# A change to a kernel

A Trainium2 kernel in raw Bass for eight cores. Each change is traced through the code before it is run; then its result is given, and at the end why.

## The inputs

From the reference program:

~~~python
D_MODEL = 1024
BATCH = 32
SEQ = 256
DEPTH = 4
DEC_BATCH = 2
DEC_SEQ = 2048
PAST_LEN = 256
GRID_W = 64
N_HEADS = 8
HEAD_DIM = 64
ATTN_WIDTH = N_HEADS * HEAD_DIM
CONV_WIDTH = D_MODEL // 2
CONV_K = 3
D_FF = 4 * D_MODEL
WIN_R = 8
WIN_C = 16
Q_BLOCK = 128
IN_COLS = 3 * ATTN_WIDTH + 3 * CONV_WIDTH + 2 * D_MODEL
SPLIT_POINTS = (ATTN_WIDTH, 2 * ATTN_WIDTH, 3 * ATTN_WIDTH,
                3 * ATTN_WIDTH + CONV_WIDTH, 3 * ATTN_WIDTH + 2 * CONV_WIDTH,
                3 * ATTN_WIDTH + 3 * CONV_WIDTH, 3 * ATTN_WIDTH + 3 * CONV_WIDTH + D_MODEL)
SCALE = HEAD_DIM ** -0.5
ALPHA = (2.0 * DEPTH) ** 0.25
BETA = (8.0 * DEPTH) ** -0.25
LN_EPS = 1e-5
def setup_inputs(seed: int = 0) -> dict:
    key = jax.random.key(seed)
    ks = jax.random.split(key, 32)
    n = jax.random.normal
    f32 = jnp.float32
    d = D_MODEL
    return {
        'x_prompt': n(ks[0], (BATCH, SEQ, d), f32),
        'x_sample': n(ks[1], (DEC_BATCH, DEC_SEQ, d), f32),
        'cache_k': n(ks[2], (DEC_BATCH, DEPTH, N_HEADS, PAST_LEN, HEAD_DIM), f32),
        'cache_v': n(ks[3], (DEC_BATCH, DEPTH, N_HEADS, PAST_LEN, HEAD_DIM), f32),
        'c': n(ks[4], (DEC_BATCH, d), f32),
        'c_ctx': n(ks[5], (d,), f32),
        'w_mod': n(ks[6], (DEPTH, d, 6 * d), f32) * (0.5 * d ** -0.5),
        'b_mod': n(ks[7], (DEPTH, 6 * d), f32) * 0.01,
        'w_in': n(ks[8], (DEPTH, d, IN_COLS), f32) * d ** -0.5,
        'rpb': n(ks[9], (DEPTH, N_HEADS, 2 * WIN_R - 1, 2 * WIN_C - 1), f32) * 0.5,
        'conv_w': n(ks[10], (DEPTH, CONV_K, CONV_WIDTH), f32) * CONV_K ** -0.5,
        'conv_b': n(ks[11], (DEPTH, CONV_WIDTH), f32) * 0.01,
        'w_attn_proj': n(ks[12], (DEPTH, ATTN_WIDTH, d), f32) * ATTN_WIDTH ** -0.5,
        'w_conv_proj': n(ks[13], (DEPTH, CONV_WIDTH, d), f32) * CONV_WIDTH ** -0.5,
        'w_o': n(ks[14], (DEPTH, d, d), f32) * (BETA * d ** -0.5),
        'ln1_g': 1.0 + 0.01 * n(ks[15], (DEPTH, d), f32),
        'ln1_b': 0.01 * n(ks[16], (DEPTH, d), f32),
        'w1': n(ks[17], (DEPTH, d, D_FF), f32) * d ** -0.5,
        'b1': 0.01 * n(ks[18], (DEPTH, D_FF), f32),
        'w2': n(ks[19], (DEPTH, D_FF, d), f32) * (BETA * D_FF ** -0.5),
        'b2': 0.01 * n(ks[20], (DEPTH, d), f32),
        'ln2_g': 1.0 + 0.01 * n(ks[21], (DEPTH, d), f32),
        'ln2_b': 0.01 * n(ks[22], (DEPTH, d), f32),
    }
~~~

## The kernel

This version passes the check below. Parts that the changes do not touch are left out, as marked.

~~~python
import numpy as np
from contextlib import ExitStack
import concourse.bass as bass
import concourse.mybir as mybir
from concourse.bass_utils import run_bass_kernel_spmd
F32 = mybir.dt.float32
BF16 = mybir.dt.bfloat16
AF = mybir.ActivationFunctionType
ALU = mybir.AluOpType
D = 1024
DEPTH = 4
H = 8
HD = 64
DFF = 4096
INC = 5120
SCALE = HD ** -0.5
ALPHA = (2.0 * DEPTH) ** 0.25
LN_EPS = 1e-5
EPS_P = LN_EPS / (ALPHA * ALPHA)
NEG = -30000.0
NCORES = 8
NKV = 2176
NFULL = 1984
NOUT = 1792
TS = (256, 768, 1280, 0, 1792)
TN = (512, 512, 512, 256, 192)
XOFF = (0, 4096, 8192, 12288, 14336)
ZW = 2032
EZ = 1806
TOP_ROWS = 18
JW = {0: (0, 2), 1: (0, 4), 2: (0, 6), 3: (0, 8), 4: (0, 8), 5: (2, 8), 6: (4, 8), 7: (6, 8)}
TO = {3: 0, 4: 8, 0: 16, 2: 18, 1: 24, 6: 28, 7: 32, 5: 34}
TO_EDGE = {4: 40, 5: 48}
NBLK = 56
QBLK = 14
UNITS = ("A0", "A1", "A2", "A3", "A4", "A5", "U0", "U1", "U2", "U3", "G0", "G1", "G2", "G3", "G4", "G5", "G6", "B0", "B1", "M0", "M1", "M2")
UNITS_OF = {"k": ("A0", "A1"), "v": ("A4", "A2"), "q": ("A3", "A5"), "u": ("A0", "A1"), "cg": ("A4", "A2"),
# ... lines 38 to 40 left out
MOD_UNITS = {1: ("M1", "M2", "G6", "M0"), 2: ("M0", "M1", "G6", "M2"), 3: ("M1", "M2", "G6", "M0")}
MOD_AT = (8, 4, 4, 4)
LOADS_AT = ((3, 5, 11, 13), (5, 7, 13, 15), (5, 7, 13, 15), (5, 7, 13, 15))
W2_UNITS = (("A3", "A5", "U0", "U1"), ("G2", "G3", "G4", "G5"))
NPB, NPT, NSC = 5, 6, 6
DVE_TILES = (2, 3)
SEMS = (("pe_out", "act_out", "dve_out", "pool_out", "const_in", "kv_x_in", "kctx_in", "vctx_in", "mask0", "mask1", "y_out")
        + tuple(f"x_in{t}" for t in range(5)) + tuple(f"spill{t}" for t in range(4))
        + tuple(f"stage{k}" for k in range(NSC)) + tuple("w_" + u for u in UNITS))
CO = {}
# ... lines 51 to 55 left out
NCONST = _at
class Counts:
    def __init__(self, sems, table):
        self.sems, self.table = sems, table
        self.reached, self.events = {}, {}
    def sig(self, sem, *names, by=1):
        self.reached[sem] = self.reached.get(sem, 0) + by
        for n in names:
            self.events[n] = (sem, self.reached[sem])
        return self.sems[sem], by
    def at(self, *name):
        if self.table is None:
            return self.sems["pe_out"], 1
        sem, value = self.table[name]
        return self.sems[sem], value
class Ring:
    def __init__(self, n):
        self.n, self.order, self.place = n, [], {}
    def take(self, *name):
        self.place[name] = len(self.order)
        self.order.append(name)
    def slot(self, *name):
        return self.place[name] % self.n
    def before(self, *name):
        k = self.place[name] - self.n
        return self.order[k] if k >= 0 else None
class Places:
    def __init__(self):
        self.last, self.had, self.where = {}, {}, {}
        self.turn = 0
    def take(self, places, *name):
        self.where[name] = tuple(places)
        self.had[name] = [self.last[p] for p in places if p in self.last]
        for p in places:
            self.last[p] = name
    def rotate(self, *name):
        self.take((self.turn % 7,), *name)
        self.turn += 1
def full_tiles(l):
    return (0, 1, 2, 3, 4) if l == 0 else (0, 1, 2, 3)
def kv_tiles(l):
    return ((0, 512), (1, 512), (2, 512), (3, 256)) + (((4, 384),) if l == 0 else ((4, 256),) if l == 1 else ())
def z_tiles(l):
    return ((0, 512), (1, 512), (2, 512), (3, 256)) + (((4, 224),) if l == 0 else ((4, 32),) if l == 1 else ())
# ... lines 100 to 153 left out
def mlp_items(l):
    return [(g, t) for g in range(4) for t in full_tiles(l)]
def norm_blocks(nt):
    blocks = [("wo", n) for n in range(1, nt)] + [("w1", 0), ("w1", 1)]
    for k in range(nt - 1):
        blocks += [("w2", k), ("w1", k + 2)]
    return dict(zip(blocks, [(j, 4 * h) for j in range(nt) for h in range(2)]))
def norm_chunks(nt, block, c):
    half = norm_blocks(nt).get(block)
    first = 4 if block == ("wo", 1) else 0
    return [(half[0], half[1] + c - first)] if half and first <= c < first + 4 else []
def mod_halves(l, k):
    j = k - MOD_AT[l]
    return (j // 2, j % 2) if l + 1 < DEPTH and 0 <= j < 24 else None
def plan():
    bank, unit = Places(), Places()
    R = {"p": Ring(NPB), "pt": Ring(NPT), "sc": Ring(NSC)}
# ... lines 171 to 174 left out
    def use(l, w):
        for kh, u in enumerate(UNITS_OF[w]):
            unit.take((u,), w, l, kh)
    def sums(l, which, t):
        bank.rotate("sum", l, which, t)
        bank.rotate("sq", l, which, t)
    def scratch(l, which, t):
        for n in ("mean", "rstd", "nmr"):
            R["sc"].take(n, l, which, t)
    def kv(l, t, n, norm):
        for i in range(4):
            bank.rotate("k", l, t, i)
            if t < 4:
                R["sc"].take("k", l, t, i)
        if norm is not None:
            sums(l - 1, 2, norm)
            scratch(l - 1, 2, norm)
        for i in range(n // 128):
            bank.rotate("v", l, t, i)
            if t < 4:
                R["sc"].take("v", l, t, i)
    for l in range(DEPTH):
        tiles = full_tiles(l)
# ... lines 198 to 259 left out
        def w1(g, t, norm=None):
            for fc in range(8):
                if norm is not None and fc == 4:
                    sums(l, 1, norm)
                    scratch(l, 1, norm)
                bank.rotate("w1", l, g, t, fc)
                R["pt"].take("w1", l, g, t, fc)
# ... lines 267 to 276 left out
        def mod_half(k):
            m = mod_halves(l, k)
            if m:
                unit.take((MOD_UNITS[l + 1][(2 * m[0] + m[1]) % 4],), "mod", l + 1, *m)
                if m[1] == 0:
                    bank.take((7,), "mod", l + 1, m[0])
# ... lines 283 to 297 left out
def emit(table):
    nc = bass.Bass("TRN2", target_bir_lowering=False)
    def din(name, shape, dt=F32):
        return nc.dram_tensor(name, list(shape), dt, kind="ExternalInput").ap()
    def dout(name, shape):
        return nc.dram_tensor(name, list(shape), F32, kind="ExternalOutput").ap()
# ... lines 304 to 319 left out
    xs_d = [nc.dram_tensor(f"xs{t}", [128, 8 * TN[t]], F32).ap() for t in range(4)]
    es = ExitStack()
    def sb(name, shape, dt):
        return es.enter_context(nc.sbuf_tensor(name, list(shape), dt))
    X = sb("X", [128, 15872], F32)
    HM = sb("HM", [128, 8, NKV], BF16)
    GK = sb("GK", [128, 14336], BF16)
    ZB = sb("ZB", [128, 8192], BF16)
    QB = sb("QB", [128, 8192], BF16)
    RING = [sb(f"RG{i}", [128, 2048], BF16) for i in range(6)]
    SCR = sb("SCR", [128, NSC * 512], F32)
    PT = [sb(f"PT{i}", [128, 512], BF16) for i in range(NPT)]
    KCX = sb("KCX", [128, 4, 256], BF16)
    VCX = sb("VCX", [128, 1536], BF16)
    MODV = sb("MODV", [128, 2, 48, 2], F32)
    DER = sb("DER", [128, 7, 2, 8], F32)
    CST = sb("CST", [128, NCONST], F32)
    ONES = sb("ONES", [128, 128], BF16)
    SCB = sb("SCB", [128, 8, 2], BF16)
    EPSC = sb("EPSC", [128, 1], F32)
    PS = [es.enter_context(nc.psum_tensor(f"PS{i}", [128, 1024], F32)) for i in range(4)]
    sems = {n: es.enter_context(nc.semaphore("s_" + n)) for n in SEMS}
    XB = X[:, :].bitcast(BF16)
    SC = [SCR[:, 512 * i:512 * (i + 1)] for i in range(NSC)]
    MS = [X[:, 896 * i:896 * (i + 1)] for i in range(2)]
    EM = [XB[:, at_:at_ + 7168].rearrange("p (h f) -> p h f", h=2) for at_ in (3584, 24576)]
    V = XB[:, 10752:10752 + 13056].rearrange("p (c h f) -> p c h f", c=17, h=4)
    KT = GK[:, 0:8704].rearrange("p (h t) -> p h t", h=4)
    PB = [GK[:, 8704 + 1024 * i:8704 + 1024 * (i + 1)].rearrange("p (e n) -> p e n", e=2) for i in range(NPB)]
    GA = GK[:, :].rearrange("p (c t) -> p c t", c=8)
    GE = VCX[:, :].rearrange("p (c t) -> p c t", c=8)
    VCX4 = VCX[:, :].rearrange("p (c h f) -> p c h f", c=2, h=4)
    Z = ZB[:, 0:4 * ZW].rearrange("p (c w) -> p c w", c=4)
    HID = [ZB[:, 4096 * i:4096 * (i + 1)].rearrange("p (c n) -> p c n", c=8) for i in range(2)]
    QA = QB[:, 0:4 * NFULL].rearrange("p (h t) -> p h t", h=4)
    YS2 = QB[:, 0:4096].rearrange("p (c n) -> p c n", c=8)
    XK = QB[:, 0:3072].bitcast(F32).rearrange("p (c n) -> p c n", c=8)
    PLACE = {f"A{i}": RING[i][:, :] for i in range(6)}
# ... lines 358 to 361 left out
    C = Counts(sems, table)
    sig, at = C.sig, C.at
    bank, unit, R = plan()
    def ps(*name):
        b = bank.where[name][0]
        return PS[b // 2][:, (b % 2) * 512:(b % 2) * 512 + 512]
    def wunit(*name):
        return PLACE[unit.where[name][0]].rearrange("p (k n) -> p k n", k=4)
    def wsem(*name):
        return "w_" + unit.where[name][0]
    pt = lambda *n: PT[R["pt"].slot(*n)]
    sc = lambda *n: SC[R["sc"].slot(*n)]
# ... lines 374 to 379 left out
    WIN_COLS = {"q": 0, "k": 512, "v": 1024, "u": 1536, "bg": 2048, "cg": 2560, "ga0": 3072, "ga1": 3584, "gc0": 4096, "gc1": 4608}
    def vslot(chunk):
        return (chunk - 2) % 17
    def zview(cc, t, shift, n=None):
        if t == 4:
            return Z[:, cc, EZ + shift:EZ + shift + (n or 192)]
        if t == 3:
            return Z[:, cc, shift:shift + 256]
        b = 258 * (1 + 2 * t)
        return Z[:, cc, b:b + 516].rearrange("p (s w) -> p s w", w=258)[:, :, shift:shift + 256]
    def like_z(ap, t):
        return ap.rearrange("p (s w) -> p s w", w=256) if t < 3 else ap
    def tensor_program(e):
        def claim(*name):
            for freed in bank.had[name]:
                e.wait_ge(*at("psg_read", *freed))
        def group(name, n, halves, lhs, rhs, part=None, chunks=None):
            if not part:
                claim(*name)
            nk = 4 * len(halves)
            for kc in range(nk) if part is None else range(4 * part, 4 * part + 4):
                w = wunit(*halves[kc // 4])[:, kc % 4, :]
                if chunks:
                    e.wait_ge(*at(*chunks, kc))
                mm = e.matmul(ps(*name)[:, 0:n], lhsT=lhs(w, kc), rhs=rhs(w, kc), start=(kc == 0), stop=(kc == nk - 1))
            return mm
        def loaded(*halves):
            for w in halves:
                e.wait_ge(*at("w", *w))
        def mod_half_group(l, g, half):
            if half == 0:
                for kh in range(2):
                    e.wait_ge(*at("w", "mod", l, g, kh))
                claim("mod", l, g)
            for fl in (2 * half, 2 * half + 1):
                for kc in range(8):
                    mm = e.matmul(ps("mod", l, g)[:, 2 * fl:2 * fl + 2],
                                  lhsT=wunit("mod", l, g, kc // 4)[:, kc % 4, fl * 128:(fl + 1) * 128], rhs=SCB[:, kc, :],
                                  start=(kc == 0), stop=(kc == 7))
            if half:
                mm.then_inc(*sig("pe_out", ("w_read", "mod", l, g, 0), ("w_read", "mod", l, g, 1), ("psg", "mod", l, g)))
# ... lines 421 to 439 left out
        def q_group(l, hp, t, last):
            wq = [("q", l, 0), ("q", l, 1)]
            if hp == 0 and t == 0:
                loaded(*wq)
            mm = group(("q", l, hp, t), TN[t], wq, lambda w, kc: w[:, hp * 128:(hp + 1) * 128], lambda w, kc: HM[:, kc, tok(t)])
            mm.then_inc(*sig("pe_out", ("psg", "q", l, hp, t), *([("w_read",) + w for w in wq] if last else [])))
        def z_group(kind, l, cc, t, n, half, first, last):
            wz = [(kind, l, 0), (kind, l, 1)]
            if first:
                loaded(*wz)
            mm = group((kind, l, cc, t), n, wz, lambda w, kc: w[:, cc * 128:(cc + 1) * 128], lambda w, kc: HM[:, kc, tok(t, n)],
                       half)
            if half:
                mm.then_inc(*sig("pe_out", ("psg", kind, l, cc, t), *([("w_read",) + w for w in wz] if last else [])))
# ... lines 454 to 540 left out
        def wo(l, t, last, norm):
            ww = [[("wo", l, ch * 2 + kh) for kh in range(2)] for ch in range(2)]
            if t == 0:
                loaded(*ww[0], *ww[1])
            e.wait_ge(*at("g1", l, t, 7))
            for oc in range(8):
                if norm is not None and oc == (2 if norm == 0 else 4):
                    ln_sums(l, 1, norm)
                mm = group(("wo", l, t, oc), TN[t], ww[oc // 4], lambda w, kc: w[:, (oc % 4) * 128:(oc % 4) * 128 + 128],
                           lambda w, kc: g1v(t, kc))
                mm.then_inc(*sig("pe_out", ("psg", "wo", l, t, oc), *([("wo", l, t)] if oc == 7 else []),
                                 *([("w_read",) + w for w in ww[0] + ww[1]] if last and oc == 7 else [])))
        def ln_sums(l, which, t):
            n = TN[t]
            claim("sum", l, which, t)
            claim("sq", l, which, t)
            for c in range(8):
                e.wait_ge(*at("ys", l, which, t, c))
                ys = YS2[:, c, 0:n] if which == 2 else g1v(t, c)
                e.matmul(ps("sum", l, which, t)[:, 0:n], lhsT=ONES[:, :], rhs=HM[:, c, tok(t)], start=(c == 0), stop=(c == 7))
                mm = e.matmul(ps("sq", l, which, t)[:, 0:n], lhsT=ONES[:, :], rhs=ys, start=(c == 0), stop=(c == 7))
            mm.then_inc(*sig("pe_out", ("psg", "sum", l, which, t), ("psg", "sq", l, which, t)))
        def w1(l, g, t, last, norm=None):
            ww = [[("w1", l, g, ch * 2 + kh) for kh in range(2)] for ch in range(2)]
            if t == 0:
                loaded(*ww[0], *ww[1])
            for fc in range(8):
                if norm is not None and fc == 4:
                    ln_sums(l, 1, norm)
                mm = group(("w1", l, g, t, fc), TN[t], ww[fc // 4], lambda w, kc: w[:, (fc % 4) * 128:(fc % 4) * 128 + 128],
                           lambda w, kc: HM[:, kc, tok(t)], chunks=("h2", l, t) if g == 0 and fc == 0 else None)
                mm.then_inc(*sig("pe_out", ("psg", "w1", l, g, t, fc),
                                 *([("w_read",) + w for w in ww[0] + ww[1]] if last and fc == 7 else [])))
        def w2(l, g, t, k, last, norm):
            ww = [[("w2", l, g, ch * 2 + kh) for kh in range(2)] for ch in range(2)]
            if t == 0:
                loaded(*ww[0], *ww[1])
            e.wait_ge(*at("ff", l, g, t, 7))
            for oc in range(8):
                if norm is not None and oc == 4:
                    ln_sums(l, 2, norm)
                mm = group(("w2", l, g, t, oc), TN[t], ww[oc // 4], lambda w, kc: w[:, (oc % 4) * 128:(oc % 4) * 128 + 128],
                           lambda w, kc: HID[k % 2][:, kc, 0:TN[t]])
                mm.then_inc(*sig("pe_out", ("psg", "w2", l, g, t, oc), *([("ff_read", l, k)] if oc == 7 else []),
                                 *([("w_read",) + w for w in ww[0] + ww[1]] if last and oc == 7 else [])))
        def mod_half(l, k):
            m = mod_halves(l, k)
            if m:
                mod_half_group(l + 1, *m)
# ... lines 590 to 615 left out
    def scalar_program(e):
        def staged(name, n):
            freed = R["sc"].before(*name)
            if freed:
                if freed[0] in "kv":
                    e.wait_ge(*at("stg_out", *freed))
                else:
                    e.wait_ge(*at("sc_read", *freed))
            e.activation(out=sc(*name)[:, 0:n], in_=ps(*name)[:, 0:n], func=AF.Identity).then_inc(
                *sig("act_out", ("stg",) + name))
        def k_evict(l, t, i, n):
            name = ("k", l, t, i)
            e.wait_ge(*at("psg", *name))
            if t < 4:
                staged(name, n)
            e.activation(out=KT[:, i, tok(t, n)], in_=ps(*name)[:, 0:n], func=AF.Identity).then_inc(
                *sig("act_out", ("psg_read",) + name, ("k_in", l, "act")))
        def v_evict(l, t, i):
            name = ("v", l, t, i)
            e.wait_ge(*at("psg", *name))
            if t < 4:
                staged(name, 512)
            if (t, i) in ((0, 0), (1, 3)):
                x = 1 if t == 0 else 2
                e.wait_ge(*(at("spill", l - 1, x) if l else at("h", 0, x)))
            e.activation(out=V[:, vslot(TS[t] // 128 + i), :, :].rearrange("p h (s f) -> p h s f", s=3)[:, :, 0:3:2, :],
                         in_=ps(*name).rearrange("p (h s f) -> p h s f", h=4, s=2), func=AF.Identity).then_inc(
                *sig("act_out", ("psg_read",) + name, ("v_in", l, "act")))
        def load_em(l, hp, n):
# ... lines 645 to 652 left out
            if n == 0 and hp >= 2:
                e.wait_ge(*at("em_read", l, hp - 2))
            e.activation(out=EM[hp % 2][:, h, qt * QBLK * 64:(qt + 1) * QBLK * 64], in_=MS[n % 2], func=AF.Exp).then_inc(
                *sig("act_out", ("ms_read",) + k, ("em", l, hp)))
        def attention(l):
# ... lines 658 to 660 left out
            for hp in range(0, 4, 2):
                for n, t in enumerate(tiles):
                    e.wait_ge(*at("psg", "q", l, hp, t))
                    e.activation(out=QA[:, hp, tok(t)], in_=ps("q", l, hp, t)[:, 0:TN[t]], func=AF.Identity).then_inc(
                        *sig("act_out", ("q", l, hp, t), ("psg_read", "q", l, hp, t)))
                    if hp == 2 and n < 4:
                        load_em(l, 1, n)
            starts = [b for b in range(nb) if steps[b][5] and steps[b][1] == 0] + [nb]
            for b in range(nb + 3):
                if b >= 3 and steps[b - 3][6]:
# ... lines 671 to 673 left out
                    if freed[0] in "kv":
                        e.wait_ge(*at("stg_out", *freed))
                    else:
                        e.wait_ge(*at("sc_read", *freed))
                    rd = sc("rden", l, hp, t)
                    e.wait_ge(*at("psg", "acc", l, hp, t))
                    e.activation(out=rd[:, 0:n], in_=ps("acc", l, hp, t, 1)[:, 0:n], func=AF.Ln).then_inc(
                        *sig("act_out", ("den_ln", l, hp, t), ("psg_read", "acc", l, hp, t, 1)))
                    e.wait_ge(*at("den_ln", l, hp, t))
                    e.activation(out=rd[:, 0:n], in_=rd[:, 0:n], func=AF.Exp, scale=-1.0).then_inc(
                        *sig("act_out", ("rden", l, hp, t)))
                if b < nb:
# ... lines 686 to 692 left out
                    if pieces[0][0] == "x":
                        e.activation(out=prob, in_=pair, func=AF.Exp, bias=cst("ctxb", 0), scale=SCALE).then_inc(
                            *sig("act_out", ("e", l, b), ("p", l, b), ("psg_read", "s", l, b)))
                    elif not masks:
                        e.activation(out=prob, in_=pair, func=AF.Exp, scale=SCALE).then_inc(
                            *sig("act_out", ("e", l, b), ("p", l, b), ("psg_read", "s", l, b)))
                    else:
                        e.activation(out=prob, in_=pair, func=AF.Exp, scale=SCALE).then_inc(
                            *sig("act_out", ("e", l, b), ("psg_read", "s", l, b)))
                    if hp < 3:
# ... lines 703 to 705 left out
        def gates(l):
            tiles = full_tiles(l)
            for rnd, gn in enumerate(("ga", "gc")):
                for half in range(2):
                    for t in tiles:
                        for ol in range(4):
                            oc = half * 4 + ol
                            freed = R["pt"].before(gn, l, t, oc)
                            if freed:
                                e.wait_ge(*at("pt_read", *freed))
                            e.wait_ge(*at("psg", gn, l, t, oc))
                            e.activation(out=pt(gn, l, t, oc)[:, 0:TN[t]], in_=ps(gn, l, t, oc)[:, 0:TN[t]],
                                         func=AF.Sigmoid).then_inc(
                                *sig("act_out", (gn, l, t, oc), ("psg_read", gn, l, t, oc)))
        def ybys(l, which, t, c):
            n = TN[t]
            e.wait_ge(*at("x_sum", l, which, t, c))
            if which == 1 and c == 0:
                e.wait_ge(*at("wo", l, t))
            if which == 2 and c == 0 and t != 0:
                ts = full_tiles(l)
                e.wait_ge(*at("psg", "sq", l, 2, ts[ts.index(t) - 1]))
            ys = YS2[:, c, 0:n] if which == 2 else g1v(t, c)
            e.activation(out=HM[:, c, tok(t)], in_=xt(t)[:, c, :], func=AF.Identity).then_inc(*sig("act_out"))
            e.activation(out=ys, in_=xt(t)[:, c, :], func=AF.Square).then_inc(*sig("act_out", ("ys", l, which, t, c)))
        def rstd(l, which, t):
            n = TN[t]
            buf = sc("rstd", l, which, t)
            e.wait_ge(*at("var", l, which, t))
            e.activation(out=buf[:, 0:n], in_=buf[:, 0:n], func=AF.Ln, bias=EPSC[:, 0:1], scale=1.0).then_inc(
                *sig("act_out", ("var_ln", l, which, t)))
            e.wait_ge(*at("var_ln", l, which, t))
            e.activation(out=buf[:, 0:n], in_=buf[:, 0:n], func=AF.Exp, scale=-0.5).then_inc(
                *sig("act_out", ("rstd", l, which, t)))
        def modulated(l, which, t, c):
            k, names = (3, ("h2", l, t)) if which == 1 else (0, ("h", l + 1, t))
            e.wait_ge(*at("x_norm", l, which, t, c))
            if which == 2 and l + 1 == DEPTH:
                e.activation(out=xt(t)[:, c, :], in_=xt(t)[:, c, :], func=AF.Identity, bias=cst("l2b", l * 8 + c),
                             scale=cst("l2g", l * 8 + c)).then_inc(*sig("act_out", ("x_next", l, 2, t, c)))
                return
            e.activation(out=HM[:, c, tok(t)], in_=xt(t)[:, c, :], func=AF.Identity, bias=der(k + 1, t, c),
                         scale=der(k, t, c)).then_inc(*sig("act_out", names + (c,), names))
        def square(l, k, fc):
            g, t = mlp_items(l)[k]
            if fc == 0 and k >= 2:
                e.wait_ge(*at("ff_read", l, k - 2))
            e.wait_ge(*at("relu", l, g, t, fc))
            e.activation(out=HID[k % 2][:, fc, 0:TN[t]], in_=pt("w1", l, g, t, fc)[:, 0:TN[t]], func=AF.Square).then_inc(
                *sig("act_out", ("ff", l, g, t, fc), ("pt_read", "w1", l, g, t, fc)))
        def mlp(l):
            tiles = full_tiles(l)
            nt = len(tiles)
            items = mlp_items(l)
            def norm_beside(block, c):
                for j, chunk in norm_chunks(nt, block, c):
                    modulated(l, 1, tiles[j], chunk)
            for n, t in enumerate(tiles):
                for c in range(8):
                    ybys(l, 1, t, c)
                    norm_beside(("wo", n), c)
                    if n == 1 and c == 3:
                        rstd(l, 1, tiles[0])
                if n >= 2:
                    rstd(l, 1, tiles[n - 1])
            for n in range(2):
                for c in range(8):
                    square(l, n, c)
                    norm_beside(("w1", n), c)
                if n == nt - 4:
                    rstd(l, 1, tiles[-1])
            for k, (g, t) in enumerate(items):
                n = tiles.index(t)
                end = k + 1 == len(items)
                if not end and k >= 1:
                    for c in range(8):
                        square(l, k + 1, c)
                        norm_beside(("w1", k + 1), c)
                        if g == 3 and n >= 2 and c < 4:
                            modulated(l, 2, tiles[n - 2], c)
                for c in range(8):
                    norm_beside(("w2", k), c)
                if g == 3:
                    for c in range(8):
                        ybys(l, 2, t, c)
                        if n >= 2 and c < 4:
                            modulated(l, 2, tiles[n - 2], c if end else 4 + c)
                    if n:
                        rstd(l, 2, tiles[n - 1])
        def ln_tail(l):
            tiles = full_tiles(l)
            kvt = kv_tiles(l + 1) if l + 1 < DEPTH else ()
            for n in range(max(2, len(kvt))):
                for c in range(12):
                    if n == 1 and c == 4:
                        rstd(l, 2, tiles[-1])
                    if n == 0 and c < 4:
                        modulated(l, 2, tiles[-3], 4 + c)
                    if c < 8 and n < len(kvt):
                        kv_evict(l + 1, n, c)
                    if c >= 4 and n < 2:
                        modulated(l, 2, tiles[len(tiles) - 2 + n], c - 4)
                if n < min(4, len(kvt)):
                    load_em(l + 1, 0, 2 * n)
                    load_em(l + 1, 0, 2 * n + 1)
        def kv_evict(l, n, c):
            kvt = kv_tiles(l)
            t, nk = kvt[n]
            if t in DVE_TILES:
                return
            if c < 4:
                k_evict(l, t, c, nk)
            elif c - 4 < nk // 128:
                v_evict(l, t, c - 4)
        e.wait_ge(*at("const"))
        e.activation(out=SCB[:, :, :], in_=CST[:, CO["cond"]:CO["cond"] + 16].rearrange("p (k n) -> p k n", k=8),
                     func=AF.Silu).then_inc(*sig("act_out", ("cond",)))
        for n in range(len(kv_tiles(0))):
            for c in range(8):
                kv_evict(0, n, c)
# ... lines 826 to 833 left out
    def vector_program(e):
        def mod_in(l, g):
            e.wait_ge(*at("psg", "mod", l, g))
            b0 = CO["bmod"] + l * 48 + g * 4
            e.tensor_tensor(out=MODV[:, l % 2, g * 4:g * 4 + 4, :], in0=ps("mod", l, g)[:, 0:8].rearrange("p (f k) -> p f k", k=2),
                            in1=CST[:, b0:b0 + 4].unsqueeze(2).to_broadcast([128, 4, 2]), op=ALU.add).then_inc(
                *sig("dve_out", ("modv", l, g), ("psg_read", "mod", l, g)))
        def modv(l, k):
            return MODV[:, l % 2, k * 8:(k + 1) * 8, :].rearrange("p c k -> p k c")
        def both(name, l):
            return CST[:, CO[name] + l * 8:CO[name] + (l + 1) * 8].unsqueeze(1).to_broadcast([128, 2, 8])
        def derive(l):
            e.wait_ge(*at("modv", l, 11))
            e.tensor_scalar_mul(out=DER[:, 2, :, :], in0=modv(l, 2), scalar1=1.0 / ALPHA).then_inc(*sig("dve_out", ("g_mix", l)))
            e.tensor_scalar_mul(out=DER[:, 5, :, :], in0=modv(l, 5), scalar1=1.0 / ALPHA).then_inc(*sig("dve_out", ("g_ff", l)))
            e.wait_ge(*at("g_ff", l))
            e.tensor_tensor(out=DER[:, 6, :, :], in0=DER[:, 5, :, :], in1=both("b2", l), op=ALU.mult).then_inc(
                *sig("dve_out", ("g_b2", l)))
            e.wait_ge(*at("g_b2", l))
            e.tensor_tensor(out=DER[:, 6, :, :], in0=DER[:, 6, :, :], in1=both("l1b", l), op=ALU.add).then_inc(*sig("dve_out"))
            e.tensor_scalar_add(out=DER[:, 3, :, :], in0=modv(l, 4), scalar1=1.0).then_inc(*sig("dve_out", ("sc2", l)))
            e.wait_ge(*at("sc2", l))
            e.tensor_tensor(out=DER[:, 4, :, :], in0=DER[:, 3, :, :], in1=both("l1b", l), op=ALU.mult).then_inc(
                *sig("dve_out", ("b_sc2", l)))
            e.tensor_tensor(out=DER[:, 3, :, :], in0=DER[:, 3, :, :], in1=both("l1g", l), op=ALU.mult).then_inc(*sig("dve_out"))
            e.wait_ge(*at("b_sc2", l))
            e.tensor_tensor(out=DER[:, 4, :, :], in0=DER[:, 4, :, :], in1=modv(l, 3), op=ALU.add).then_inc(
                *sig("dve_out", ("derived", l)))
            e.wait_ge(*at("derived", l))
        def derive_next(l):
            e.wait_ge(*at("modv", l, 3))
            e.tensor_scalar_add(out=DER[:, 0, :, :], in0=modv(l, 1), scalar1=1.0).then_inc(*sig("dve_out", ("sc1", l)))
            e.wait_ge(*at("sc1", l))
            if l == 0:
                e.tensor_scalar_add(out=DER[:, 1, :, :], in0=modv(l, 0), scalar1=0.0).then_inc(*sig("dve_out", ("der_h", l)))
            else:
                e.tensor_tensor(out=DER[:, 1, :, :], in0=DER[:, 0, :, :], in1=both("l2b", l - 1), op=ALU.mult).then_inc(
                    *sig("dve_out", ("b_sc1", l)))
                e.tensor_tensor(out=DER[:, 0, :, :], in0=DER[:, 0, :, :], in1=both("l2g", l - 1), op=ALU.mult).then_inc(
                    *sig("dve_out"))
                e.wait_ge(*at("b_sc1", l))
# ... lines 875 to 877 left out
        def attention(l):
# ... lines 879 to 882 left out
            def evict_between(units):
                for kind, cc, zt_, half in units:
# ... lines 885 to 887 left out
                    elif half:
# ... lines 889 to 895 left out
                        else:
                            e.wait_ge(*at("u", l, cc, zt_))
                            e.tensor_tensor(out=dst, in0=src, in1=dst, op=ALU.mult).then_inc(
                                *sig("dve_out", ("z", l), ("psg_read", kind, l, cc, zt_)))
            for hp in range(1, 4, 2):
                for t in tiles:
                    e.wait_ge(*at("psg", "q", l, hp, t))
                    e.tensor_copy(out=QA[:, hp, tok(t)], in_=ps("q", l, hp, t)[:, 0:TN[t]]).then_inc(
                        *sig("dve_out", ("q", l, hp, t), ("psg_read", "q", l, hp, t)))
            for b in range(nb + 3):
                if b < nb:
                    evict_between(between[b])
                if b >= 3 and steps[b - 3][6]:
# ... lines 909 to 911 left out
                    e.tensor_tensor(out=QA[:, hp, tok(t)], in0=ps("acc", l, hp, t, 0)[:, 0:n],
                                    in1=sc("rden", l, hp, t)[:, 0:n], op=ALU.mult).then_inc(
                        *sig("dve_out", ("attn", l, hp, t), ("psg_read", "acc", l, hp, t, 0), ("sc_read", "rden", l, hp, t)))
                if b >= nb:
                    continue
                hp, t, pieces, masks, cols, first, last = steps[b]
                if masks:
# ... lines 919 to 921 left out
                    for off, src, w in masks:
                        e.tensor_tensor(out=prob[:, :, off:off + w], in0=prob[:, :, off:off + w],
                                        in1=EM[hp % 2][:, :, src:src + w], op=ALU.mult).then_inc(
                            *sig("dve_out", ("p", l, b), ("em_read", l, hp)))
            halo(l)
        def halo(l):
# ... lines 928 to 930 left out
            e.memset(Z[:, :, 0:1], 0.0).then_inc(*sig("dve_out"))
            e.tensor_tensor(out=zb[:, :, 1:7, 0], in0=zb[:, :, 0:6, 256], in1=fl(0, 6), op=ALU.mult).then_inc(*sig("dve_out"))
            if l <= 1:
                e.tensor_tensor(out=Z[:, :, EZ], in0=zb[:, :, 6, 256], in1=CST[:, CO["flag"] + 6:CO["flag"] + 7].to_broadcast([128, 4]),
                                op=ALU.mult).then_inc(*sig("dve_out"))
                e.tensor_tensor(out=zb[:, :, 6, 257], in0=Z[:, :, EZ + 1], in1=CST[:, CO["flag"] + 6:CO["flag"] + 7].to_broadcast([128, 4]),
                                op=ALU.mult).then_inc(*sig("dve_out"))
            else:
                e.memset(Z[:, :, EZ - 1:EZ], 0.0).then_inc(*sig("dve_out"))
            e.tensor_tensor(out=zb[:, :, 0:6, 257], in0=zb[:, :, 1:7, 1], in1=fl(0, 6), op=ALU.mult).then_inc(
                *sig("dve_out", ("halo", l)))
            e.wait_ge(*at("halo", l))
        def kv_evict(l):
            for t in DVE_TILES:
# ... lines 945 to 947 left out
                for w, i in [("k", i) for i in range(4)] + [("v", i) for i in range(n // 128)]:
# ... lines 949 to 951 left out
                    if freed:
                        e.wait_ge(*at(*(("stg_out",) if freed[0] in "kv" else ("sc_read",)), *freed))
                    e.wait_ge(*at("psg", *name))
                    e.tensor_copy(out=sc(*name)[:, 0:cols], in_=ps(*name)[:, 0:cols]).then_inc(*sig("dve_out", ("stg",) + name))
                    if w == "k":
                        e.tensor_copy(out=KT[:, i, tok(t)], in_=ps(*name)[:, 0:n]).then_inc(
                            *sig("dve_out", ("psg_read",) + name, ("k_in", l, "dve")))
                    else:
                        e.tensor_copy(out=V[:, vslot(TS[t] // 128 + i), :, :].rearrange("p h (s f) -> p h s f", s=3)[:, :, 0:3:2, :],
                                      in_=ps(*name).rearrange("p (h s f) -> p h s f", h=4, s=2)).then_inc(
                            *sig("dve_out", ("psg_read",) + name, ("v_in", l, "dve")))
        def conv(l, t, cc):
# ... lines 964 to 966 left out
            if freed[0] in "kv":
                e.wait_ge(*at("stg_out", *freed))
            s = like_z(sc("conv", l, t, cc)[:, 0:n], t)
            e.tensor_scalar(out=s, in0=zview(cc, t, 1), scalar1=CST[:, wb + 1:wb + 2], scalar2=cst("cb", l * 4 + cc),
                            op0=ALU.mult, op1=ALU.add).then_inc(*sig("dve_out", ("conv_mid", l, t, cc)))
            e.wait_ge(*at("conv_mid", l, t, cc))
            e.scalar_tensor_tensor(out=s, in0=zview(cc, t, 0), scalar=CST[:, wb:wb + 1], in1=s, op0=ALU.mult,
# ... lines 974 to 977 left out
        def gates(l):
            tiles = full_tiles(l)
            for half in range(2):
                for t in tiles:
                    n = TN[t]
                    for ol in range(4):
                        oc = half * 4 + ol
                        if half == 1:
# ... lines 986 to 988 left out
                            e.tensor_tensor(out=zview(ol, t, 1), in0=like_z(ps("bg", l, t, ol)[:, 0:n], t),
                                            in1=like_z(sc("conv", l, t, ol)[:, 0:n], t), op=ALU.mult).then_inc(
                                *sig("dve_out", ("bgz", l, t, ol), ("psg_read", "bg", l, t, ol), ("sc_read", "conv", l, t, ol)))
                        e.wait_ge(*at("ga", l, t, oc))
                        e.wait_ge(*at("psg", "ap", l, t, oc))
                        e.tensor_tensor(out=g1v(t, oc), in0=ps("ap", l, t, oc)[:, 0:n], in1=pt("ga", l, t, oc)[:, 0:n],
                                        op=ALU.mult).then_inc(
                            *sig("dve_out", ("g_attn", l, t, oc), ("psg_read", "ap", l, t, oc), ("pt_read", "ga", l, t, oc)))
            for half in range(2):
                for t in tiles:
                    n = TN[t]
                    for ol in range(4):
                        oc = half * 4 + ol
                        freed = R["pt"].before("gconv", l, t, oc)
                        if freed:
                            e.wait_ge(*at("pt_read", *freed))
                        tmp = pt("gconv", l, t, oc)
                        e.wait_ge(*at("gc", l, t, oc))
                        e.wait_ge(*at("psg", "cp", l, t, oc))
                        e.tensor_tensor(out=tmp[:, 0:n], in0=ps("cp", l, t, oc)[:, 0:n], in1=pt("gc", l, t, oc)[:, 0:n],
                                        op=ALU.mult).then_inc(
                            *sig("dve_out", ("gconv", l, t, oc), ("psg_read", "cp", l, t, oc), ("pt_read", "gc", l, t, oc)))
                        e.wait_ge(*at("gconv", l, t, oc))
                        e.tensor_tensor(out=g1v(t, oc), in0=g1v(t, oc), in1=tmp[:, 0:n], op=ALU.add).then_inc(
                            *sig("dve_out", ("g1", l, t, oc), ("pt_read", "gconv", l, t, oc)))
        def residual(l, which, name, t, oc, kind, after=None):
            if after:
                e.wait_ge(*at(*after))
            e.wait_ge(*at("psg", *name))
            e.scalar_tensor_tensor(out=xt(t)[:, oc, :], in0=ps(*name)[:, 0:TN[t]], scalar=der(kind, t, oc), in1=xt(t)[:, oc, :],
                                   op0=ALU.mult, op1=ALU.add).then_inc(
                *sig("dve_out", ("x_sum", l, which, t, oc), ("psg_read",) + name, ("x_acc",) + name))
        def ln_chain(l, which, t):
            n = TN[t]
            mean, var, sq = (sc(x, l, which, t)[:, 0:n] for x in ("mean", "rstd", "nmr"))
            for x in ("mean", "rstd", "nmr"):
                freed = R["sc"].before(x, l, which, t)
                if freed and freed[0] in "kv":
                    e.wait_ge(*at("stg_out", *freed))
            e.wait_ge(*at("psg", "sum", l, which, t))
            e.tensor_scalar_mul(out=mean, in0=ps("sum", l, which, t)[:, 0:n], scalar1=1.0 / D).then_inc(
                *sig("dve_out", ("mean", l, which, t), ("psg_read", "sum", l, which, t)))
            e.wait_ge(*at("mean", l, which, t))
            e.tensor_tensor(out=sq, in0=mean, in1=mean, op=ALU.mult).then_inc(*sig("dve_out", ("mean_sq", l, which, t)))
            e.wait_ge(*at("mean_sq", l, which, t))
            e.scalar_tensor_tensor(out=var, in0=ps("sq", l, which, t)[:, 0:n], scalar=1.0 / D, in1=sq, op0=ALU.mult,
                                   op1=ALU.subtract).then_inc(
                *sig("dve_out", ("var", l, which, t), ("psg_read", "sq", l, which, t)))
        def ln_shift(l, which, t):
            n = TN[t]
            mean, rs, nmr = (sc(x, l, which, t)[:, 0:n] for x in ("mean", "rstd", "nmr"))
            e.wait_ge(*at("rstd", l, which, t))
            e.scalar_tensor_tensor(out=nmr, in0=mean, scalar=-1.0, in1=rs, op0=ALU.mult, op1=ALU.mult).then_inc(
                *sig("dve_out", ("nmr", l, which, t), ("sc_read", "mean", l, which, t)))
        def ln_apply(l, which, t, c):
            n = TN[t]
            x = xt(t)[:, c, :]
            if c == 0:
                ln_shift(l, which, t)
            e.tensor_tensor(out=x, in0=x, in1=sc("rstd", l, which, t)[:, 0:n], op=ALU.mult).then_inc(
                *sig("dve_out", ("x_rstd", l, which, t, c), ("sc_read", "rstd", l, which, t)))
            e.wait_ge(*at("x_rstd", l, which, t, c))
            e.tensor_tensor(out=x, in0=x, in1=sc("nmr", l, which, t)[:, 0:n], op=ALU.add).then_inc(
                *sig("dve_out", ("x_norm", l, which, t, c), ("sc_read", "nmr", l, which, t)))
        def relu(l, g, t, fc):
            freed = R["pt"].before("w1", l, g, t, fc)
            if freed:
                e.wait_ge(*at("pt_read", *freed))
            e.wait_ge(*at("psg", "w1", l, g, t, fc))
            e.tensor_scalar(out=pt("w1", l, g, t, fc)[:, 0:TN[t]], in0=ps("w1", l, g, t, fc)[:, 0:TN[t]],
                            scalar1=cst("b1", l * 32 + g * 8 + fc), scalar2=0.0, op0=ALU.add, op1=ALU.max).then_inc(
                *sig("dve_out", ("relu", l, g, t, fc), ("psg_read", "w1", l, g, t, fc)))
        def mod_turn(l, k):
            m = mod_halves(l, k)
            if m and m[1]:
                mod_in(l + 1, m[0])
        def mlp(l):
            tiles = full_tiles(l)
            nt = len(tiles)
            items = mlp_items(l)
            def norm_beside(block, c):
                for j, chunk in norm_chunks(nt, block, c):
                    ln_apply(l, 1, tiles[j], chunk)
# ... lines 1072 to 1118 left out
        for t in range(5):
            e.wait_ge(*at("x", t))
            for c in range(8):
                e.tensor_scalar(out=HM[:, c, tok(t)], in0=xt(t)[:, c, :], scalar1=der(0, t, c), scalar2=der(1, t, c),
                                op0=ALU.mult, op1=ALU.add).then_inc(*sig("dve_out", ("h", 0, t, c), ("h", 0, t)))
            if t == 4:
                e.wait_ge(*at("xk"))
                for c in range(8):
                    e.tensor_scalar(out=HM[:, c, NFULL:NKV], in0=XK[:, c, :], scalar1=der(0, t, c), scalar2=der(1, t, c),
                                    op0=ALU.mult, op1=ALU.add).then_inc(*sig("dve_out", ("h", 0, t)))
        for l in range(DEPTH):
            kv_evict(l)
# ... lines 1131 to 1134 left out
    def gpsimd_program(e):
        def load(wd, l, r0, c0, *name):
            for freed in unit.had[name]:
                e.wait_ge(*at("w_read", *freed))
            e.dma_start(out=wunit(*name), in_=wd[l, r0:r0 + 512, c0:c0 + 512].rearrange("(k p) n -> p k n", p=128)).then_inc(
                *sig(wsem(*name), ("w",) + name, by=16))
        def load_in(l, w):
            for kh in range(2):
                load(win_d, l, kh * 512, WIN_COLS[w], w, l, kh)
        def load_ctx(l):
            e.dma_start(out=KCX[:, :, :], in_=kctx_d[l]).then_inc(*sig("kctx_in", ("kctx", l), by=16))
            e.dma_start(out=VCX[:, :].rearrange("p (c n) -> p c n", c=2), in_=vctx_d[l]).then_inc(
                *sig("vctx_in", ("vctx", l), by=16))
        def affine(l, which, t):
            if which == 2 and t == 4:
                return
            for c in range(8):
                if which == 1:
                    g, b, after = cst("l1g", l * 8 + c), der(6, t, c), ("h2", l, t, c)
                else:
                    g, b = cst("l2g", l * 8 + c), cst("l2b", l * 8 + c)
                    after = ("h", l + 1, t, c)
                e.wait_ge(*at(*after))
                e.tensor_scalar(out=xt(t)[:, c, :], in0=xt(t)[:, c, :], scalar1=g, scalar2=b, op0=ALU.mult, op1=ALU.add).then_inc(
                    *sig("pool_out", ("x_next", l, which, t, c)))
        def load_mod(l, g, kh):
            load(wmod_d, l, kh * 512, g * 512, "mod", l, g, kh)
        def mod_half(l, k):
            m = mod_halves(l, k)
            if m:
                load_mod(l + 1, *m)
# ... lines 1166 to 1197 left out
            def load_w1(g):
                for ch in range(2):
                    for kh in range(2):
                        load(w1_d, l, kh * 512, g * 1024 + ch * 512, "w1", l, g, ch * 2 + kh)
            def load_w2(g):
                for ch in range(2):
                    for kh in range(2):
                        load(w2_d, l, g * 1024 + kh * 512, ch * 512, "w2", l, g, ch * 2 + kh)
# ... lines 1206 to 1210 left out
            e.wait_ge(*at("psg", "sq", l, 1, tiles[-1]))
# ... lines 1212 to 1233 left out
        def kv_out(l, t):
            for w in "kv":
                for i in range(4 if w == "k" else TN[t] // 128):
                    k = R["sc"].slot(w, l, t, i)
                    e.wait_ge(*at("stg", w, l, t, i))
                    if w == "k":
                        e.dma_start(out=kT_o[l, i * 128:(i + 1) * 128, tok(t)], in_=SC[k][:, 0:TN[t]]).then_inc(
                            *sig(f"stage{k}", ("stg_out", w, l, t, i), by=16))
                    else:
                        e.dma_start(out=v_o[l, TS[t] + i * 128:TS[t] + (i + 1) * 128, :], in_=SC[k][:, :]).then_inc(
                            *sig(f"stage{k}", ("stg_out", w, l, t, i), by=16))
        def spill(l, t):
            e.wait_ge(*at("x_next", l, 2, t, 7))
            e.dma_start(out=xs_d[t][:, :], in_=X[:, XOFF[t]:XOFF[t] + 8 * TN[t]]).then_inc(
                *sig(f"spill{t}", ("spill", l, t), by=16))
        def tables(l, hp, first, count):
            for n in range(first, first + count):
                k = (l, hp * 2 + n // 4, n % 4)
                if hp == 0 and n == 0:
                    e.wait_ge(*(at("spill", l - 1, 0) if l else at("h", 0, 0)))
                if hp or n >= 2:
                    m = hp * 8 + n - 2
                    e.wait_ge(*at("ms_read", l, m // 4, m % 4))
                e.dma_start(out=MS[n % 2], in_=mtab_d[l, k[1], :, k[2] * QBLK * 64:(k[2] + 1) * QBLK * 64]).then_inc(
                    *sig(f"mask{n % 2}", ("ms",) + k, by=16))
        def back(l, t):
            src = x_d[t] if l == 0 or t == 4 else xs_d[t]
            if l:
                e.wait_ge(*at("spill", l - 1, t))
            e.dma_start(out=X[:, XOFF[t]:XOFF[t] + 8 * TN[t]], in_=src[:, :]).then_inc(
                *sig(f"x_in{t}", ("x_back", l, t), by=16))
# ... lines 1265 to 1301 left out
        def _(e):
            tensor_program(e)
        @block.scalar
        def _(e):
            scalar_program(e)
        @block.vector
        def _(e):
            vector_program(e)
        @block.gpsimd
        def _(e):
            gpsimd_program(e)
        @block.sync
        def _(e):
            sync_program(e)
    es.close()
    return nc, C.events
def build_program():
    _, table = emit(None)
    return emit(table)[0]
def _pc(v, nchunk):
    Ld = v.shape[0]
    return np.ascontiguousarray(v.reshape(Ld, nchunk, 128).transpose(2, 0, 1).reshape(128, Ld * nchunk))
def _tiled(x):
    n = x.shape[0]
    return np.ascontiguousarray(x.reshape(n, 8, 128).transpose(2, 1, 0).reshape(128, 8 * n))
# ... lines 1327 to 1336 left out
    for c, (j0, j1), at, base in places:
# ... lines 1338 to 1356 left out
_NC_CACHE = {}
_HOOK = {}
def kernel(x_prompt, x_sample, cache_k, cache_v, c, c_ctx, w_mod, b_mod, w_in, rpb, conv_w, conv_b,
# ... lines 1360 to 1411 left out
    R = res.results
    def tokens(core):
        y = np.empty((NOUT, D), np.float32)
        for t in range(4):
            y[TS[t]:TS[t] + TN[t]] = R[core][f"y{t}"].reshape(128, 8, TN[t]).transpose(2, 1, 0).reshape(TN[t], D)
        return y
# ... lines 1418 to 1436 left out
~~~

## The check

Each version is built for the chip and then run in the instruction-level simulator with its race detector on. The run must end, and the outputs must be finite and agree with the reference within bounds. A version can fail by a data race, a semaphore race, a deadlock, NaN or inf, wrong values, a read of memory that it has not written, or a refusal by the build. The simulator fills memory that was never written with NaN and refuses most reads of bytes that still belong to an earlier tile.

## Change 1, to the kernel above

~~~diff
--- before.py
+++ after.py
@@ -728,6 +728,17 @@
             ys = YS2[:, c, 0:n] if which == 2 else g1v(t, c)
             e.activation(out=HM[:, c, tok(t)], in_=xt(t)[:, c, :], func=AF.Identity).then_inc(*sig("act_out"))
             e.activation(out=ys, in_=xt(t)[:, c, :], func=AF.Square).then_inc(*sig("act_out", ("ys", l, which, t, c)))
+        def mean(l, which, t):
+            n = TN[t]
+            for x in ("mean", "nmr"):
+                freed = R["sc"].before(x, l, which, t)
+                if freed:
+                    e.wait_ge(*at(*(("stg_out",) if freed[0] in "kv" else ("sc_read",)), *freed))
+            e.wait_ge(*at("psg", "sum", l, which, t))
+            e.activation(out=sc("mean", l, which, t)[:, 0:n], in_=ps("sum", l, which, t)[:, 0:n], func=AF.Identity,
+                         scale=1.0 / D).then_inc(*sig("act_out", ("mean", l, which, t)))
+            e.activation(out=sc("nmr", l, which, t)[:, 0:n], in_=ps("sum", l, which, t)[:, 0:n], func=AF.Square,
+                         scale=1.0 / D).then_inc(*sig("act_out", ("mean_sq", l, which, t), ("psg_read", "sum", l, which, t)))
         def rstd(l, which, t):
             n = TN[t]
             buf = sc("rstd", l, which, t)
@@ -765,13 +776,18 @@
                     ybys(l, 1, t, c)
                     norm_beside(("wo", n), c)
                     if n == 1 and c == 3:
+                        mean(l, 1, tiles[0])
                         rstd(l, 1, tiles[0])
+                    if n >= 2 and c == 5:
+                        mean(l, 1, tiles[n - 1])
                 if n >= 2:
                     rstd(l, 1, tiles[n - 1])
             for n in range(2):
                 for c in range(8):
                     square(l, n, c)
                     norm_beside(("w1", n), c)
+                    if n == nt - 4 and c == 5:
+                        mean(l, 1, tiles[-1])
                 if n == nt - 4:
                     rstd(l, 1, tiles[-1])
             for k, (g, t) in enumerate(items):
@@ -788,6 +804,8 @@
                 if g == 3:
                     for c in range(8):
                         ybys(l, 2, t, c)
+                        if n and c == 5:
+                            mean(l, 2, tiles[n - 1])
                         if n >= 2 and c < 4:
                             modulated(l, 2, tiles[n - 2], c if end else 4 + c)
                     if n:
@@ -798,6 +816,7 @@
             for n in range(max(2, len(kvt))):
                 for c in range(12):
                     if n == 1 and c == 4:
+                        mean(l, 2, tiles[-1])
                         rstd(l, 2, tiles[-1])
                     if n == 0 and c < 4:
                         modulated(l, 2, tiles[-3], 4 + c)
@@ -1020,16 +1039,10 @@
                 *sig("dve_out", ("x_sum", l, which, t, oc), ("psg_read",) + name, ("x_acc",) + name))
         def ln_chain(l, which, t):
             n = TN[t]
-            mean, var, sq = (sc(x, l, which, t)[:, 0:n] for x in ("mean", "rstd", "nmr"))
-            for x in ("mean", "rstd", "nmr"):
-                freed = R["sc"].before(x, l, which, t)
-                if freed and freed[0] in "kv":
-                    e.wait_ge(*at("stg_out", *freed))
-            e.wait_ge(*at("psg", "sum", l, which, t))
-            e.tensor_scalar_mul(out=mean, in0=ps("sum", l, which, t)[:, 0:n], scalar1=1.0 / D).then_inc(
-                *sig("dve_out", ("mean", l, which, t), ("psg_read", "sum", l, which, t)))
-            e.wait_ge(*at("mean", l, which, t))
-            e.tensor_tensor(out=sq, in0=mean, in1=mean, op=ALU.mult).then_inc(*sig("dve_out", ("mean_sq", l, which, t)))
+            var, sq = (sc(x, l, which, t)[:, 0:n] for x in ("rstd", "nmr"))
+            freed = R["sc"].before("rstd", l, which, t)
+            if freed and freed[0] in "kv":
+                e.wait_ge(*at("stg_out", *freed))
             e.wait_ge(*at("mean_sq", l, which, t))
             e.scalar_tensor_tensor(out=var, in0=ps("sq", l, which, t)[:, 0:n], scalar=1.0 / D, in1=sq, op0=ALU.mult,
                                    op1=ALU.subtract).then_inc(
~~~

### Trace

1. The hunks in order.
 - New ScalarE helper `mean(l, which, t)`: waits for the old owners of the `"mean"` and `"nmr"` scratch slots and for `("psg","sum",...)`. It writes sum/D into mean and (sum/D)² into nmr, and signals `mean`, `mean_sq` and `psg_read sum` on `act_out`.
 - Calls in `mlp`: tile 0 at wo item 1, c=3, before `rstd`; tiles[n-1] at wo item n≥2, c=5; tiles[-1] at `square` block n=nt-4, c=5; `which`=2 tiles[n-1] at c=5 of the g=3 `ybys` loop.
 - Call in `ln_tail` at n=1, c=4, before `rstd`.
 - `ln_chain` on VectorE loses both mean instructions, the psg wait and two of three slot waits. It keeps the rstd slot wait, `mean_sq`, and the var instruction.

2. Operands. ScalarE reads a PSUM fp32 bank and writes SBUF fp32, which the Trainium skill's PSUM page allows. `Identity` is already used here from PSUM to SBUF fp32, and `Square` on SBUF inputs. `scale=1.0 / D` precedes the function, so Square(sum/D) is the old mean·mean. N is at most 512, one bank. Values stay equivalent up to rounding.

3. Does VectorE still know that the sq bank is ready, with its psg wait gone? `ln_sums` signals both names with one increment: `("psg","sum",...)`, `("psg","sq",...)`, on the last matmul. ScalarE waits for that value before `mean`, and VectorE waits for `mean_sq`. The sq read is therefore behind the matmul. ScalarE reads the sum bank, VectorE the sq bank; `bank.rotate` gives them neighbouring, different banks. The bank's next PE user waits on `psg_read sum`, which now sits on the second, later ScalarE read. `act_out` rises by one per instruction, so that value also covers the first read.

4. Mean and nmr as data. `ln_shift` reads mean after waiting for `rstd`, a later `act_out` value. It overwrites nmr on VectorE after its own var read of it. Var already waited for `mean_sq`, so ScalarE's write precedes both. Closed by `e.wait_ge(*at("mean_sq", l, which, t))`.

5. Slot reuse, six slots, three per norm: norm i reuses norm i-2 in like positions. Formerly VectorE both read and rewrote these slots; now ScalarE rewrites two, so a cross-engine wait is needed. `("sc_read",)` plus freed supplies it; the nmr event keeps its last occurrence, `ln_apply` c=7. Other owners: `rden` has `sc_read`, `conv` has `sc_read`, and k/v take `stg_out`. The rstd slot is still written first by VectorE, and its former non-kv users were read there.

6. Can those waits come too early for ScalarE? For nt=5 the halves fall as (0,0)@wo1, (0,4)@wo2, (1,0)@wo3, (1,4)@wo4, (2,0)@w1-0, (2,4)@w1-1. Mean of tile 2 at wo3 c=5 needs tile 0 chunk 7, done at wo2 c=3. Tile 3 at wo4 c=5 needs tile 1, done at wo4 c=3. Tile 4 at w1-1 c=5 needs tile 2, done at w1-1 c=3. For nt=4: tile 3 at w1-0 c=5 needs tile 1, done at w1-0 c=3. All precede. At c=5 in these later blocks `norm_chunks` gives nothing, so no `modulated` sits wrongly before `mean`. In wo1, chunks start at c=4, after the c=3 mean.

7. PE side. Tile 0 sums come before oc=2, and x_sum 3 needs wo oc=3, issued afterwards. The sum bank is next wanted seven takes on: sum, sq, oc2..oc6, then oc7. ScalarE's c=3 call needs only oc≤3, so oc7 gets its bank. For other tiles sums precede oc=4; takes are sum, sq, 4, 5, 6, 7, next 0, next 1. The c=5 call needs oc=5 only. The w1 and w2 blocks count alike.

8. Are the last tile's sums really in w1 block nt-4, since the calls in `tensor_program`'s driver are omitted? For nt=5, old `ln_chain` overwrote tile 2's slots without a non-kv wait, so it had to follow `ln_apply` of tile 2 chunk 7 at w1-1 c=3. Had the sums stood in w1-0, w1-1 fc=1 would need their bank before that point, and the passing version would hang. Block 1 fits. For nt=4, ScalarE's old `rstd` at the end of block 0 makes block 0 or earlier likely; block 0 is the block in `plan`'s pattern, though its call line is unseen.

9. `ln_tail`, the suspicious call: ScalarE evicts k0..k3 of kv tile 1 before `mean`. Were the sums in kv tile 0, k1 of tile 1 would need the sum bank and everything would stop. But in that layout v3 of tile 0 would reuse mean's slot (mean, rstd, nmr, v0, v1, v2, v3), and `staged` waits `sc_read mean`, which needs the `rstd` ScalarE issues only at n=1. The passing version would have hung. Were they in kv tile 2, eight takes (v0..v3, k0..k3) would precede them while ScalarE stood in `rstd` before v0's eviction. Kv tile 1 remains: k0..k3, sum, sq, v. ScalarE reaches `mean` just after k3.

10. Its slot owners there are v2 of tile 0 and k0 of tile 1. Both are already staged, and `kv_out` drains them. Old `ln_chain` waited for the same DMAs ahead of the same `rstd`, so no new cycle comes from SyncE. Those waits also place old `ln_chain` after ScalarE's n=0 `modulated` of tiles[-2], so VectorE must already have issued those `ln_apply`s before it. At l=3 there is no kv; the freed owner is tiles[-3], finished in n=0 c<4. VectorE's order there is in omitted lines.

11. `which`=2 in g=3: mean of tiles[n-1] at c=5 needs the slots of tile n-3, applied in the previous item. In the last item this is tiles[-4], complete. `modulated` of tiles[n-2] ends at c=3, before it.

12. The remaining question is VectorE's order: `ln_chain` now waits for ScalarE, which first waits for x_sum 5 (3 for tile 0, relu 5 in w1). A `ln_chain` standing between residual 4 and residual 5 would close a cycle. VectorE's `mlp` calls are left out. The chosen indices, one past where the sums are issued (oc 2→3, 4→5), suit a chain after that residual, but this cannot be proved from the printed lines.

13. Weighing. No unordered access appears. The riskiest new access is ScalarE's write of the nmr slot, closed by the `sc_read`/`stg_out` wait in `mean`. The sole open fault is a hang from the hidden placement of `ln_chain`; every placement that can be inferred agrees with the new calls. The forecast is a pass.

Verdict before the run: it passes the check (chance of passing: 80 in 100).

### Result

The version deadlocked.

~~~text
DeadlockException: Deadlock detected!
simulate(): machine quiescent with 5 timeline(s) still parked — deadlock:
  Core 0: ACT waits for PE, PE waits for ACT.
  Core 0: ACT is stuck at I-26865 (EventSemaphore, just before kernel.py:729): s_pe_out (Sem100) is 505 and must be >= 506. PE I-4129 (Matmult, kernel.py:404) would add 1, but comes 8 instructions after I-4121, where PE is stuck; 2485 more instructions would add to it.
  Core 0: PE is stuck at I-4121 (EventSemaphore, just before kernel.py:404): s_act_out (Sem101) is 318 and must be >= 328. ACT I-26866 (Activation, kernel.py:729) would add 1, but comes 1 instruction after I-26865, where ACT is stuck; 2253 more instructions would add to it.
  Core 0: DVE is stuck at I-32844 (EventSemaphore, just before kernel.py:1047): s_act_out (Sem101) is 318 and must be >= 328. ACT I-26866 (Activation, kernel.py:729) would add 1, but comes 1 instruction after I-26865, where ACT is stuck; 2253 more instructions would add to it.
  Core 0: PL is stuck at I-39947 (EventSemaphore, just before kernel.py:1171): s_act_out (Sem101) is 318 and must be >= 333. ACT I-26866 (Activation, kernel.py:729) would add 1, but comes 1 instruction after I-26865, where ACT is stuck; 2253 more instructions would add to it.
  Core 0: SP is stuck at I-41129 (EventSemaphore, just before kernel.py:1260): s_pool_out (Sem103) is 0 and must be >= 48. PL I-39948 (TensorScalarPtr, kernel.py:1171) would add 1, but comes 1 instruction after I-39947, where PL is stuck; 231 more instructions would add to it.
~~~

## Trying a fix

ACT's wait stands in `ybys`: at c=0 it wants `at("wo", l, t)`, the `oc == 7` increment of the current tile, s_pe_out 506. PE is held in `claim` before that group's eight matmuls, wanting s_act_out 328. In item 1 the takes are sum, sq, oc2 to oc7, so with seven rotating banks oc7 takes the sum bank. From 318, `ybys` c=0 to 3 adds 8 and `mean` adds 2: 328. So `mean(l, 1, tiles[0])` stands behind a wait for oc7, and oc7 behind `mean`; DVE waits for the same 328 as `mean_sq`. A repair can put this `mean` ahead of that tile's first `ybys`. Elsewhere in `mlp`, sums come at oc=4, and the bank returns only in the next block, so those calls lack this cycle.

~~~diff
--- before.py
+++ after.py
@@ -773,9 +773,10 @@
                     modulated(l, 1, tiles[j], chunk)
             for n, t in enumerate(tiles):
+                if n == 1:
+                    mean(l, 1, tiles[0])
                 for c in range(8):
                     ybys(l, 1, t, c)
                     norm_beside(("wo", n), c)
                     if n == 1 and c == 3:
-                        mean(l, 1, tiles[0])
                         rstd(l, 1, tiles[0])
                     if n >= 2 and c == 5:
~~~

The moved `mean` needs only the tile 0 sums, which PE issues before oc2 from `ys` values ScalarE has already signalled, and scratch owners released earlier. It then frees the bank for oc7 and lets VectorE form the variance before `rstd` at c=3. The later calls at c=5 still rest on the left-out VectorE order: a `ln_chain` before residual 5 or relu 5 would hang next. That is the main remaining risk, and its likely placement fits. Chance of passing: 77 in 100.

The patched version passed the check.

The run confirms that the moved `mean` ends the deadlock, and the patched version, not run on a chip, passed. The patch cures the fault. No `mean` is given up, and the order added is slight: `ybys` at c=0 already waited for oc 7, which TensorE issues after the tile 0 sums. The c=5 calls, whose `ln_chain` order the forecast guessed from left-out lines, passed with the rest.

## Why change 1 failed

A bank release must not stand behind a wait for the group that claims the bank. The rule comes from `claim`, which holds TensorE until `psg_read` of the bank's former owner, and from in-order engines.

Before the change `ln_chain` on VectorE released the sum bank, outside ScalarE's order; since that kernel passed, no wait for tile 1's oc 7 stood ahead of it there.

On a chip these in-order semaphore waits would also hang.

The trace in hindsight. Step 7 is false where it says "ScalarE's c=3 call needs only oc≤3, so oc7 gets its bank." It had just counted oc7 onto the sum bank, but took `x_sum` as the only wait in front of `mean`. The printed `ybys` also waits for `wo` at c=0, and `wo` signals that name only at `oc == 7`. Reading both gives the cycle.

"The c=5 call needs oc=5 only" is false for the wo blocks for the same reason. There the conclusion survives: the sums stand before oc 4, so the bank is next claimed by the next tile's oc 1 (after the last tile, by w1's fc 1), after this tile's oc 7.

Step 12 repeats the omission by listing only `x_sum` and `relu` waits. It and step 13 put the open risk in VectorE's hidden order, but VectorE was stuck only as a consequence, and the patched version passed with the c=5 calls where they were. Step 6 checked slots, not this wait.

To carry over. When a PSUM bank's release moves to another engine, list every wait ahead of the new release on that engine, including once-per-tile waits inside helpers, and check that none needs the matmul group that next claims the bank.
